# A change to a kernel

A Trainium2 kernel in Tile. Each change is traced through the code before it is run; then its result is given, and at the end why.

## The inputs

From the reference program:

~~~python
D_MODEL = 1024
BATCH = 1
SEQ = 512
DEPTH = 1
PLE_DIM = 256
MIX_WIDTH = D_MODEL
ATTN_WIDTH = MIX_WIDTH // 2
SGU_WIDTH = MIX_WIDTH - ATTN_WIDTH
HEAD_DIM = 64
N_ATTN_HEADS = ATTN_WIDTH // HEAD_DIM
N_SGU_GROUPS = 4
SGU_GROUP_DIM = SGU_WIDTH // N_SGU_GROUPS
SGU_CHUNK = 128
DILATION_PAIRS = ((128, 1), (512, 4), (2048, 16))
QBLK = 128
D_FF = ((8 * D_MODEL + 3 * 256 - 1) // (3 * 256)) * 256
PROJ_COLS = 3 * ATTN_WIDTH + 2 * SGU_WIDTH
EPS = 1e-6
NEG = -1e30
DEPTH_2 = 2
N_MIXERS = 2
N_A_LAYERS = (DEPTH_2 + 1) // 2
N_B_LAYERS = DEPTH_2 // 2
Q_BLOCK = 128
SB_HEADS = 16
SB_HEAD_DIM = D_MODEL // SB_HEADS
DSA_HEADS = 16
DSA_LATENT = 128
DSA_V_DIM = D_MODEL // DSA_HEADS
IDX_HEADS = 8
IDX_DIM = 64
TOPK_MAX = 256
DSA_IN = DSA_HEADS * DSA_LATENT + DSA_LATENT + IDX_HEADS * IDX_DIM + IDX_DIM + IDX_HEADS
NUM_BUCKETS = 32
MAX_DISTANCE = 128
FFN_DIM = 2816
CONV_W = 3
RMS_EPS = 1e-6
NEG_2 = -1e30
_drawn_inputs = setup_inputs
def setup_inputs(seed=0):
    out = dict(first_inputs(seed))
    for name, value in second_inputs(seed + 1).items():
        if name != "x":
            out[name + "_2"] = value
    return out
def setup_inputs(seed=0):
    import zlib
    import numpy as np
    out = dict(_drawn_inputs(seed))
    spreads = {}
    factors = {'sgu_ln_g': 3.478,
     'sgu_ln_b': 6.822,
     'b_pe_gate': 8.0,
     'ada_b_2': 6.372,
     'norm_mix_2': 6.356,
     'norm_ffn_2': 4.896,
     'dsa_q_norm_2': 8.0,
     'dsa_k_norm_2': 8.0,
     'rel_bias_2': 5.067,
     'ffn_conv_b_2': 8.0}
    for name, (base, spread) in spreads.items():
        noise = np.random.default_rng([zlib.crc32(name.encode()), seed]).standard_normal(out[name].shape)
        drawn = base * np.exp(spread * noise) if base else spread * noise
        out[name] = __import__('jax').numpy.asarray(drawn.astype(out[name].dtype))
    for name, factor in factors.items():
        out[name] = (out[name] * factor).astype(out[name].dtype)
    return out
~~~

## The kernel

This version passes the check below. Parts that the changes do not touch are left out, as marked.

~~~python
# ... lines 1 to 3 stand in the diff
import concourse.tile as tile
from concourse import mybir
F32 = mybir.dt.float32
F32R = mybir.dt.float32r
BF16 = mybir.dt.bfloat16
AF = mybir.ActivationFunctionType
ALU = mybir.AluOpType
PSUM = bass.MemoryType.PSUM
P = 128
S = 512
NB = S // P
D = 1024
# ... lines 16 to 18 left out
EPS = 1e-6
NEG = -1e30
SENT = -3.0e38
# ... lines 22 to 28 stand in the diff
    ("ln_pre_mix", 8), ("sgu_ln_g", 1), ("attn_out_norm", 4), ("sgu_out_norm", 4),
    ("ln_post_mix", 8), ("ln_pre_ffn", 8), ("ln_post_ffn", 8), ("b_pe_gate", 8),
    ("norm_mix0", 8), ("norm_mix1", 8), ("norm_ffn0", 8), ("norm_ffn1", 8),
# ... lines 32 to 37 left out
def t5_buckets():
    out = []
    for n in range(S):
        if n < 16:
            out.append(n)
        else:
            v = 16 + int(math.log(n / 16) / math.log(128 / 16) * 16)
            out.append(min(v, 31))
    return out
class K:
# ... lines 48 to 52 left out
    def t(self, pool, shape, dt=F32, tag="t", bufs=None):
        self.n += 1
        return pool.tile(list(shape), dt, name=f"{tag}_{self.n}", tag=tag, bufs=bufs)
# ... lines 56 to 64 left out
    def matmul(self, *args, **kw):
        self.queue(self.nc.tensor.matmul(*args, **kw))
    def transpose(self, *args):
        self.queue(self.nc.tensor.transpose(*args))
    def unit(self, src, widths=(512, 512), eng=None):
        nc = self.nc
        n = sum(widths)
        raw = self.t(self.wp, [P, UNIT], F32, "raw", bufs=4)
        nc.sync.dma_start(raw[:, :n], src[:, :n])
        out, c = [], 0
        for w in widths:
            hi = self.t(self.wp, [P, 512], F32R, "whi", bufs=7)
            lo = self.t(self.wp, [P, 512], F32R, "wlo", bufs=7)
# ... lines 78 to 82 left out
    def mm3(self, out, wh, wl, xh, xl, start, stop):
        mm = self.matmul
        mm(out, wl, xh, start=start, stop=False)
        mm(out, wh, xh, start=False, stop=False)
        mm(out, wh, xl, start=False, stop=stop)
    def units(self, srcs):
        nc = self.nc
        raws, out = [], [[] for _ in srcs]
        for src in srcs:
            raws.append(self.t(self.wp, [P, UNIT], F32, "raw", bufs=4))
            nc.sync.dma_start(raws[-1], src)
        for j in range(2):
            for raw, o in zip(raws, out):
                hi = self.t(self.wp, [P, 512], F32R, "whi", bufs=7)
                lo = self.t(self.wp, [P, 512], F32R, "wlo", bufs=7)
# ... lines 98 to 103 left out
        for _ in self.slab_steps(pss, parts, xs, m, per, ks, n):
            pass
    def slab_steps(self, pss, parts, xs, m=P, per=4, ks=None, n=None):
        n = n or len(xs)
        pause = False
        for k in range(n) if ks is None else ks:
            xh, xl = xs[k]
            s = slice(k % per * m, k % per * m + m)
            for ps, w in zip(pss, parts):
# ... lines 113 to 115 left out
                hi, lo = w[k // per]
                self.mm3(ps, hi[:, s], lo[:, s], xh, xl, k == 0, k == n - 1)
    def tokmajor(self, pss, srcs, xs):
        for _ in self.tok_steps(pss, srcs, xs):
            pass
    def tok_steps(self, pss, srcs, xs):
        w = []
        for k in range(KD):
# ... lines 124 to 126 left out
            hi, lo = w[k % 2]
            for tb in range(NB):
                ts = slice(tb * P, (tb + 1) * P)
                self.mm3(pss[tb], xh[:, ts], xl[:, ts], hi, lo, k == 0, k == KD - 1)
                if (k, tb) != (KD - 1, NB - 1):
                    yield
    def bank(self, tag):
        return self.t(self.pp, [P, S], F32, tag, bufs=BANKS[tag])
    def any_ps(self):
        self.turn = (self.turn + 1) % 5
        return self.bank("sc" if self.turn > 2 else "mm")
    def mm_ps(self):
        return self.bank("mm")
# ... lines 140 to 146 stand in the diff
        if acc is None:
            return self.square(src, self.t(pool or self.sp, [P, S], F32, tag, bufs=1))
        (eng or self.nc.gpsimd).tensor_add(acc, acc, self.square(src))
        return acc
    def square(self, src, out=None):
        sq = self.t(self.sp, [P, S], F32, "sq", bufs=2) if out is None else out
        self.nc.scalar.activation(sq, src, AF.Square)
        return sq
    def rsqrt(self, x, tag="rc", bufs=3, scale=1.0, pool=None):
        nc = self.nc
        n = x.shape[-1]
        i = self.t(self.sp, [P, 16], mybir.dt.int32, "rsi", bufs=2)[:, :n]
        nc.vector.tensor_single_scalar(i, x.bitcast(mybir.dt.int32), 1, op=ALU.logical_shift_right)
        nc.vector.tensor_scalar(i, i, -1.0, float(0x5F3759DF), op0=ALU.mult, op1=ALU.add)
        y = i.bitcast(F32)
        t = self.t(self.sp, [P, 16], F32, "rst", bufs=2)[:, :n]
        for k in range(3):
            z = self.t(pool or self.sp, [P, n], F32, tag, bufs=bufs) if k == 2 else y
            nc.vector.tensor_mul(t, y, y)
            nc.vector.scalar_tensor_tensor(t, t, -0.5, x, op0=ALU.mult, op1=ALU.mult)
# ... lines 167 to 170 left out
    def stats(self, src, ones, out=None):
        rc = self.norm_cols(src, ones)
        return rc, self.norm_rows(rc, out)
    def norm_cols(self, src, ones):
        nc = self.nc
        pc = self.tr_ps()
        for tb in range(NB):
            self.matmul(pc[:, tb:tb + 1], src[:, tb * P:(tb + 1) * P], ones[:, 0:1], start=True, stop=True)
        ms = self.t(self.sp, [P, NB], F32, "ms", bufs=2)
        nc.vector.tensor_scalar(ms, pc[:, :NB], EPS, None, op0=ALU.add)
        rc = self.t(self.sp, [P, NB], F32, "rc", bufs=3)
        nc.gpsimd.tensor_tensor(rc, ms, self.mhalf[:, :NB], op=ALU.pow)
        return rc
    def norm_rows(self, rc, out=None):
        nc = self.nc
        pb = self.tr_ps()
        for tb in range(NB):
            self.matmul(pb[:, tb * P:(tb + 1) * P], rc[:, tb:tb + 1].to_broadcast([P, P]),
                             self.ident, start=True, stop=True)
        if out == "psum":
            return pb
        if out == "bc":
            R = self.t(self.cp, [P, D], F32, "bc", bufs=1)[:, :S]
        else:
            R = self.t(self.sp, [P, S], F32, "R", bufs=1) if out is None else out
        nc.vector.tensor_copy(R, pb)
        return R
    def split(self, src, i, kind="h", pool=None):
        pool = pool or self.xp
        hi = self.t(pool, [P, S], F32R, f"{kind}h{i}", bufs=1)
        lo = self.t(pool, [P, S], F32R, f"{kind}l{i}", bufs=1)
        self.nc.scalar.copy(hi, src)
        self.nc.vector.tensor_sub(lo, src, hi.bitcast(F32))
        return hi, lo
    def split_scaled(self, src, col, i, kind="h", pool=None):
        pool = pool or self.xp
        tags = (f"hl{2 * i}", f"hl{2 * i + 1}") if kind == "hl" else (f"{kind}h{i}", f"{kind}l{i}")
        hi, lo = (self.t(pool, [P, S], F32R, tag, bufs=1) for tag in tags)
        self.nc.scalar.activation(hi, src, AF.Copy, scale=col)
        self.nc.vector.scalar_tensor_tensor(lo, src, col, hi.bitcast(F32), op0=ALU.mult, op1=ALU.subtract)
        return hi, lo
    def col(self, name, i=0):
        c = COLS[name] + i
        return self.consts[:, c:c + 1]
    def build(self):
        tc, nc, a = self.tc, self.nc, self.a
        with ExitStack() as ctx:
            cp = ctx.enter_context(tc.tile_pool(name="const", bufs=1))
            self.wp = ctx.enter_context(tc.tile_pool(name="w", bufs=1))
            self.xp = ctx.enter_context(tc.tile_pool(name="x", bufs=1))
            self.sp = ctx.enter_context(tc.tile_pool(name="small", bufs=1))
            self.dp = ctx.enter_context(tc.tile_pool(name="dram", bufs=1, space=bass.MemoryType.DRAM))
            self.pp = ctx.enter_context(tc.tile_pool(name="banks", bufs=1, space=PSUM))
            self.cp = cp
            X = [self.t(self.xp, [P, S], F32, f"X{k}") for k in range(KD)]
# ... lines 226 to 242 left out
            row = self.t(cp, [P, D], F32, "bc", bufs=1)[:1]
# ... lines 244 to 251 left out
            X, M, R = self.mixer_a(X)
# ... lines 253 to 273 left out
    def mixer_a(self, X):
        tc, nc, a = self.tc, self.nc, self.a
        xs = []
        def take(k):
            if k:
                nc.sync.dma_start(X[k], a["x"][:, k])
            xs.append(self.split_scaled(X[k], self.col("ln_pre_mix", k), k))
            return xs[k]
        with ExitStack() as ctx:
            mp = ctx.enter_context(tc.tile_pool(name="mixa", bufs=1))
# ... lines 284 to 289 left out
            for k in range(KD):
                acc = self.add_square(acc, X[k])
            rc0, R0 = self.stats(acc, self.ones1k)
            pv = self.four()
# ... lines 294 to 301 stand in the diff
            nc.gpsimd.affine_select(wmT, wmT, pattern=[[0, 4], [1, P]], compare_op=ALU.is_ge, fill=0.0,
                                    base=0, channel_multiplier=-1)
            bsr = self.t(pm2, [1, 512], F32, "bsr")
# ... lines 305 to 310 left out
            for tb in range(NB):
                z = self.t(pm2, [P, 512], F32, f"z{tb}")
                nc.scalar.activation(z, pz[tb], AF.Gelu_apprx_tanh, scale=rc0[:, tb:tb + 1])
                for g in range(4):
                    st = self.t(pm2, [P, 6], F32, "bnst", bufs=4)
                    nc.vector.bn_stats(st, z[:, g * P:(g + 1) * P])
                    nc.vector.bn_aggr(mv[:, tb * 4 + g, :], st)
                zt.append(z)
# ... lines 319 to 333 left out
            sacc, ms = None, [None] * 8
            for g in range(4):
                pu = self.mm_ps()
# ... lines 337 to 341 left out
                for tb in range(NB):
                    self.matmul(pmx[:, tb * P:(tb + 1) * P], zt[tb][:, g * P:(g + 1) * P], wmT[:, g, :],
                                     start=True, stop=True)
                m = self.t(pm2, [P, S], F32, "m", bufs=2)
                nc.vector.scalar_tensor_tensor(m.rearrange("p (b i) -> p b i", b=NB),
                                               pmx.rearrange("p (b i) -> p b i", b=NB), self.col("sgu_ln_g"),
                                               RB[:, g:g + 1, :].to_broadcast([P, NB, P]), op0=ALU.mult, op1=ALU.add)
                nc.vector.tensor_mul(u, u, m)
                ms[4 + g] = self.split_scaled(u, self.col("sgu_out_norm", g), 4 + g, "m", mp)
                sacc = self.add_square(sacc, u, mp, "sacc")
            dist, base = self.dilated_bias(pm2, mp)
            gctx.close()
# ... lines 354 to 360 stand in the diff
                if j == 0:
                    self.stack_q(qs[i % 2], ps, -0.125, R0)
                else:
# ... lines 364 to 370 stand in the diff
                ps = self.sc_ps()
                self.stacked(ps, qs[h // 2 % 2], ks[h // 2], h % 2, qb)
                sb = self.t(at, [P, S], F32, "sb", bufs=2)
                nm = self.t(at, [P, 1], F32, "nm", bufs=3)
# ... lines 375 to 388 stand in the diff
                for j in (1, 0):
# ... lines 390 to 404 stand in the diff
                    yield
# ... lines 406 to 412 stand in the diff
                pss.append(self.mm_ps())
                self.slabs(pss[-1:], [self.unit(a["w_out"][n][:, :512], (512,))], ms[:4])
                if n == 0:
                    rc = self.norm_cols(aacc, self.ones512)
                if n == 1:
                    Ra = self.norm_rows(rc, self.t(mp, [P, S], F32, "sacc", bufs=1))
            for n in range(8):
                if n < 3:
                    ps = pss[n]
                else:
                    ps = self.mm_ps()
                    self.slabs([ps], [self.unit(a["w_out"][n][:, :512], (512,))], ms[:4])
                m = self.t(at, [P, S], F32, "sb", bufs=2)
                nc.vector.tensor_mul(m, ps, Ra)
                nc.vector.tensor_add(M[n], M[n], m)
                macc = self.add_square(macc, M[n], eng=nc.vector if n == 7 else None)
                if n:
                    nc.scalar.mul(M[n - 1], M[n - 1], self.col("ln_post_mix", n - 1))
# ... lines 431 to 457 stand in the diff
            pass
        self.order(False)
    def stack_q(self, out, src, scale, R=None):
        nc = self.nc
        if R is not None:
            f = self.t(self.sp, [P, S], F32, "sq", bufs=2)
            nc.vector.scalar_tensor_tensor(f, src, scale, R, op0=ALU.mult, op1=ALU.mult)
            src, scale = f, 1.0
# ... lines 466 to 471 stand in the diff
        nc = self.nc
        k = self.t(pool, [P, 2, 2, S], F32R, "k", bufs=2)
        if R is not None:
            f = self.t(self.sp, [P, S], F32, "sq", bufs=2)
            nc.vector.tensor_mul(f, src, R)
            src = f
# ... lines 478 to 484 stand in the diff
        n = max((qb + 1) * P, 256)
        for j in (1, 0):
            self.matmul(ps[:, :n], q[:, h, qb * P:(qb + 1) * P], k[:, h % k.shape[1], j, :n], start=j == 1, stop=stop and j == 0)
    def post(self, X, M, R, k):
        self.nc.vector.tensor_mul(M[k], M[k], R)
        self.nc.vector.tensor_add(X[k], X[k], M[k])
    def dilated_bias(self, pool, keep):
# ... lines 492 to 507 left out
        nc.vector.tensor_scalar(base, cnt, 0.0, 1e30, op0=ALU.is_equal, op1=ALU.mult)
        for c in (2, 3):
            nc.vector.tensor_scalar(t2, cnt, float(c), -math.log(c), op0=ALU.is_equal, op1=ALU.mult)
            nc.vector.tensor_add(base, base, t2)
        nc.gpsimd.affine_select(base, base, pattern=[[-1, S]], compare_op=ALU.is_ge, fill=1e30,
                                base=S - P, channel_multiplier=1)
# ... lines 514 to 545 stand in the diff
        with tc.tile_pool(name="ffn", bufs=1) as fp:
            ps = self.four()
            w = self.units([a["w_gate_up"][i] for i in range(4)])
            for k in range(KD):
                self.post(X, M, R, k)
                xs.append(self.split_scaled(X[k], self.col("ln_pre_ffn", k), k))
            self.slabs(ps, w, xs)
            for k in range(KD):
                acc = self.add_square(acc, X[k])
            _, R = self.stats(acc, self.ones1k)
            self.ada = (step for l in range(2) for step in self.ada_steps(l))
            hs = []
            for n in range(KF):
                if n > 1:
                    for j in range(2):
                        ps.append(self.any_ps())
# ... lines 562 to 573 left out
            for k in range(2):
                e = self.t(self.sp, [P, S], F32, "sq", bufs=2)
                nc.scalar.dma_start(e, a["p"][:, k])
                hi = self.t(fp, [P, S], F32R, "g", bufs=2)
                lo = self.t(fp, [P, S], F32R, "u", bufs=2)
# ... lines 579 to 588 left out
            _, R = self.stats(macc, self.ones1k, out="psum")
            E = []
            for n in range(8):
# ... lines 592 to 594 left out
                hi, lo = w[n % 4 // 2]
# ... lines 596 to 622 left out
        ps = self.any_ps()
# ... lines 624 to 631 left out
        for _ in range(n):
            next(self.ada, None)
    def dots(self, jobs):
        nc, raw = self.nc, None
        for i, (src, row, out) in enumerate(jobs):
# ... lines 637 to 641 left out
    def ada_steps(self, l):
# ... lines 643 to 655 left out
        for _ in range(3):
            yield
        pt = self.tr_ps()
# ... lines 659 to 681 left out
    def enter(self, X, b, ws):
# ... lines 683 to 685 left out
        self.slabs(pss, w, self.xd, ks=range(0, 2))
        rc = self.norm_cols(self.acc, self.ones1k)
        self.slabs(pss, w, self.xd, ks=range(2, 3))
        R = self.norm_rows(rc)
        self.slabs(pss, w, self.xd, ks=range(3, KD))
# ... lines 691 to 698 left out
        def operand(pool, tag):
            xs = []
            for k in range(KD):
                hi = self.t(self.xp, [P, S], F32R, f"hh{k}", bufs=1)
                lo = self.t(self.xp, [P, S], F32R, f"hl{k}", bufs=1)
# ... lines 704 to 711 left out
    def project(self, X, src, ms, l, gate, b):
        state = {}
        def start(k):
            if not state:
                state.update(ps=[self.mm_ps() for _ in range(3)], w=self.units([src[i] for i in range(3)]), k=0)
            for j in range(state["k"], k):
                yield from self.slab_steps(state["ps"], state["w"], ms, ks=[j], n=KD)
                yield
            state["k"] = k
        def early():
            yield from start(KD - 2)
            state["ps"].append(self.sc_ps())
            state["w"].append(self.unit(src[3]))
            yield from self.slab_steps(state["ps"][3:], state["w"][3:], ms, ks=range(KD - 2), n=KD)
            yield
            yield from start(KD - 1)
        def rest():
            self.begin()
            ps, w = state["ps"], state["w"]
            self.slabs(ps, w, ms, ks=range(state["k"], KD))
            for n in range(KD):
                if not ps:
                    ps = [self.mm_ps()]
                    self.slabs(ps, [self.unit(src[n])], ms)
                self.residual(X, n, ps.pop(0), l, gate, b)
        return early, rest
    def mixer_sb(self, X):
        tc, nc, a = self.tc, self.nc, self.a
        with tc.tile_pool(name="sb", bufs=1) as mp:
# ... lines 741 to 743 left out
            nc.vector.tensor_copy(identb, self.ident)
            dmask = self.t(mp, [P, S], F32, "keep", bufs=2)[:, :P]
            nc.vector.memset(dmask, 0.0)
            nc.gpsimd.affine_select(dmask, dmask, pattern=[[-1, P]], compare_op=ALU.is_gt, fill=NEG, base=0, channel_multiplier=1)
            dmaskb = self.t(mp, [P, P], BF16, "dmaskb")
# ... lines 749 to 755 stand in the diff
                    self.stack_q(qs[i % 2], src, 0.125)
                else:
                    ks[i] = self.stack_k(mp, src)
            xs = operand(mp, lambda k: f"mh{k}" if k < 6 else f"ml{k - 6}")
            for i in range(2):
                for j in range(2):
                    take(i, j, slab(2 * i + j))
# ... lines 763 to 769 stand in the diff
                ps = self.sc_ps()
                self.stacked(ps, qs[h // 2 % 2], ks[h // 2], h % 2, qb, False)
# ... lines 772 to 797 stand in the diff
                        pq = self.mm_ps()
                        yield from self.slab_steps([pq], [self.unit(w[8 + 2 * i + j])], xs)
                        take(i, j, pq)
                        yield
                yield from early()
# ... lines 803 to 809 stand in the diff
        with tc.tile_pool(name="ffn", bufs=1) as fp:
            w = a["ffn_w_up"][l]
# ... lines 812 to 815 left out
            hs = []
            for n in range(KF):
                ys = []
                for j in range(2):
# ... lines 820 to 828 left out
                    nc.scalar.activation(y, ps, AF.Identity, bias=cc[:, 3, f:f + 1], scale=tap[2])
                    for d in (1, 2):
                        nc.vector.scalar_tensor_tensor(y[:, d:], ps[:, :S - d], tap[2 - d], y[:, d:], op0=ALU.mult, op1=ALU.add)
                    ys.append(y)
# ... lines 833 to 835 left out
                hs.append(self.split(g, n, "H", fp))
            self.begin()
            for n in range(8):
                ps = self.down(a["ffn_w_down"][l, n], hs)
                self.step(2)
                self.residual(X, n, ps, l, 5, 2 * l + 2)
    def mixer_dsa(self, X):
        tc, nc, a = self.tc, self.nc, self.a
        with ExitStack() as ctx:
            Tw = self.Tw
            mp = ctx.enter_context(tc.tile_pool(name="dsa", bufs=1))
            w = a["dsa_w_in"]
# ... lines 848 to 855 stand in the diff
                    nc.vector.scalar_tensor_tensor(q[other, h, :], u[hs], bias[hs], q[hs, h, :].bitcast(F32),
                                                   op0=ALU.add, op1=ALU.subtract)
                return q
# ... lines 859 to 870 stand in the diff
                if h == 0:
                    nc.vector.tensor_sub(ki[hs, 0, 1, :], pk[0:64], ki[hs, 0, 0, :].bitcast(F32))
                else:
                    nc.scalar.copy(ki[hs, 0, 1, :], ki[0:64, 0, 1, :].bitcast(F32))
            wiT = self.t(mp, [P, S], F32, "Th", bufs=2)[:IH]
            nc.scalar.mul(wiT, pk[64:72], IH ** -0.5)
            pw = self.tr_ps()
            for qb in range(NB):
                self.transpose(pw[:, qb * IH:(qb + 1) * IH], wiT[:, qb * P:(qb + 1) * P], self.ident[:IH, :IH])
            wi = self.t(mp, [P, NB, IH], F32, "wi")
            nc.vector.tensor_copy(wi, pw[:, :NB * IH].rearrange("p (b h) -> p b h", b=NB))
            work, left = [None] * NB, {}
            def index(qb, h):
                L = (qb + 1) * P
                if h == 0:
                    work[qb] = self.t(mp, [P, L], F32, f"isc{qb}")
# ... lines 887 to 893 stand in the diff
                else:
                    nc.vector.scalar_tensor_tensor(isc[:, :L], r[:, :L], wi[:, qb, h:h + 1], isc[:, :L],
                                                   op0=ALU.mult, op1=ALU.add)
                if h == IH - 1:
                    nc.gpsimd.affine_select(isc[:, L - P:L], isc[:, L - P:L], pattern=[[-1, P]], compare_op=ALU.is_ge,
                                            fill=NEG, base=0, channel_multiplier=1)
                    left[qb] = TOPK // 8
            def rounds(n):
                for _ in range(n):
# ... lines 903 to 908 left out
                    L = (qb + 1) * P
                    m8 = self.t(mp, [P, 8], F32, "m8", bufs=8)
                    nc.vector.max(m8, work[qb][:, :L])
                    nc.vector.match_replace(work[qb][:, :L], m8, work[qb][:, :L], SENT)
            ones32 = self.t(mp, [P, 32], F32, "ones32")
            nc.vector.memset(ones32, 1.0 / DH / 8)
            Q, rq = [], []
# ... lines 916 to 921 left out
            def norms(h, n=4):
                rows = self.t(self.sp, [P, S], F32, "R", bufs=1)
                for j in range(n):
                    sq = self.square(Q[h - n + 1 + j])
# ... lines 926 to 931 left out
                pt = self.sc_ps()
# ... lines 933 to 936 left out
                r_ = self.rsqrt(ms_.rearrange("p b j -> p (b j)"), f"rq{h}", 1, 128.0 ** -0.5, mp)
                neg = self.t(mp, [P, NB * n], F32, f"rn{h}")
                nc.vector.tensor_scalar(neg, r_, -1.0, None, op0=ALU.mult)
                inv = self.t(mp, [P, NB * n], F32, f"ri{h}")
                nc.vector.reciprocal(inv, r_)
                for j in range(n):
                    rq.append([x.rearrange("p (b j) -> p b j", b=NB)[:, :, j] for x in (r_, neg, inv)])
            V = []
            def ahead():
                norm = iter(())
                for h in range(5):
                    if h == 4:
                        wu = self.unit(a["dsa_w_uv"])
                    for _ in query(h):
                        yield
                        next(norm, None)
                    yield
                    if h == 2:
                        sq = self.square(lat)
# ... lines 956 to 974 stand in the diff
                    for _ in query(h):
                        yield
                        next(norm, None)
                    yield
# ... lines 979 to 982 left out
            nc.scalar.copy(lh, lat)
            nc.vector.tensor_sub(ll, lat, lh.bitcast(F32))
            kn, steps = [], ahead()
            self.order(True)
            for _ in range(6):
                next(steps)
            n = 0
            for qb in (3, 2, 1):
                for h in range(IH):
                    index(qb, h)
                    next(steps)
                    n += 1
                    rounds(n % 2)
            for _ in steps:
# ... lines 997 to 1001 left out
            pick = [None] * NB
            for qb in range(NB):
                L = (qb + 1) * P
                if qb == 0:
                    pk_ = self.t(mp, [P, L], F32, "pick0")
                    nc.vector.memset(pk_, 0.0)
                else:
                    pk_ = work[qb]
                    nc.vector.tensor_scalar(pk_[:, :L], work[qb][:, :L], SENT, NEG, op0=ALU.not_equal, op1=ALU.mult)
                nc.gpsimd.affine_select(pk_[:, L - P:L], pk_[:, L - P:L], pattern=[[-1, P]], compare_op=ALU.is_ge,
# ... lines 1012 to 1043 stand in the diff
                for h in range(10, 16):
                    for _ in query(h):
                        yield
                        next(norm, None)
                    yield
                    if h in (11, 13, 15):
                        norm = norms(h, 4 if h == 11 else 2)
                for _ in early():
# ... lines 1052 to 1064 stand in the diff
            v = b[min(max(x - P + 1, 0), S - 1)]
            if runs and runs[-1][0] == v:
                runs[-1][2] = x + 1
            else:
                runs.append([v, x, x + 1])
        for v, x0, x1 in runs:
            nc.gpsimd.tensor_copy(row[:, x0:x1], rb[:, v:v + 1].to_broadcast([DH, x1 - x0]))
        self.Tw = self.dp.tile([DH, 1024], F32, name="Tw", tag="Tw")
        nc.gpsimd.dma_start(self.Tw, row)
def lay_out(i):
    import numpy as np
# ... lines 1076 to 1083 left out
    def pairs(a, b):
# ... lines 1085 to 1116 left out
    sb, ds, up = i["sb_w_in_2"][0], i["dsa_w_in_2"][0], i["ffn_w_up_2"]
# ... lines 1118 to 1134 left out
def kernel(_stop=99, **inputs):
# ... lines 1136 to 1149 left out
~~~

## The check

Each version is built for the chip and then run in the instruction-level simulator with its race detector on. The run must end, and the outputs must be finite and agree with the reference within bounds. A version can fail by a data race, a semaphore race, a deadlock, NaN or inf, wrong values, a read of memory that it has not written, or a refusal by the build. The simulator fills memory that was never written with NaN and refuses most reads of bytes that still belong to an earlier tile. Tile gives a tile its slot at its first write; tiles of one tag take their slots in the order in which the code first writes them, while other ready work may be reordered; a deadlock over slots is found when the kernel is built. The race detector takes semaphore waits and drains, with what follows from them, as order. Queue order serves between TensorE's matmuls and transposes, except in the row-tile case below; on another engine it does not order a compute instruction's write after an earlier compute instruction's read, whatever the distance. It also counts as data races, when nothing orders them, two engines on one PSUM bank and 32-partition quadrant, reads included; two matmuls from different row tiles of one tiling mode into one bank and quadrant; and two Pool instructions in which different Q7 cores both read or both write the same 16 partitions, the cores being counted from each operand's start partition. A wait on an engine's compute instruction covers its earlier compute instructions. Most reads of SBUF or PSUM bytes last written under another tensor's name are refused, padding included.

## Change 1, to the kernel above

~~~diff
--- before.py
+++ after.py
@@ -1,3 +1,4 @@
+import itertools
 import math
 from contextlib import ExitStack
 import concourse.bass as bass
@@ -22,7 +23,7 @@
 TOPK = 128
 AH, SBH, DH, IH = 8, 16, 16, 8
 UNIT = 1024
-BANKS = {"mm": 3, "sc": 2, "po": 1}
+BANKS = {"mm": 3, "sc": 2, "tt": 2, "po": 1}
 COLS = {}
 _n = 0
 for _name, _w in (
@@ -140,7 +141,7 @@
     def sc_ps(self):
         return self.bank("sc")
     def tr_ps(self):
-        return self.t(self.pp, [P, 2, S], F32, "tt", bufs=1)[:, 0, :]
+        return self.bank("tt")
     def four(self):
         return [self.bank("mm"), self.bank("mm"), self.bank("mm"), self.bank("po")]
     def add_square(self, acc, src, pool=None, tag="acc", eng=None):
@@ -294,8 +295,15 @@
             self.tokmajor(pv, [w0[8 + i] for i in range(4)], xs)
             V = []
             for tb in range(NB):
-                v = self.t(mp, [P, 512], F32, f"v{tb}")
-                nc.scalar.activation(v, pv[tb], AF.Copy, scale=rc0[:, tb:tb + 1])
+                c = rc0[:, tb:tb + 1]
+                if tb == NB - 1:
+                    v = self.t(mp, [P, 512], F32, f"v{tb}")
+                    nc.scalar.activation(v, pv[tb], AF.Copy, scale=c)
+                else:
+                    v = self.t(mp, [P, AH, P], F32R, f"v{tb}")
+                    src = pv[tb].rearrange("p (h d) -> p h d", d=64)
+                    nc.scalar.activation(v[:, :, :64], src, AF.Copy, scale=c)
+                    nc.vector.scalar_tensor_tensor(v[:, :, 64:], src, c, v[:, :, :64].bitcast(F32), op0=ALU.mult, op1=ALU.subtract)
                 V.append(v)
             wmT = self.t(pm2, [P, 4, P], F32, "wmT")
             nc.scalar.dma_start(wmT, a["wsT"])
@@ -354,7 +362,7 @@
             at = ctx.enter_context(tc.tile_pool(name="atta", bufs=1))
             qs = [self.t(at, [P, 2, S], F32R, f"qs{b}") for b in range(2)]
             self.rel_bias(at)
-            aacc, ks = [None], {}
+            aacc, ks, o = [None], {}, [None]
             def project(i, j):
                 ps = self.mm_ps()
                 yield from self.slab_steps([ps], [self.unit(w0[12 + 2 * i + j])], xs)
@@ -364,7 +372,7 @@
                     ks[i] = self.stack_k(at, ps, R0)
             bias = {}
             def block(h, qb):
-                if qb == 0:
+                if qb == NB - 1:
                     bias[h] = self.t(at, [P, S], F32, "Bt", bufs=1)
                     nc.vector.scalar_tensor_tensor(bias[h], dist, 2.0 ** (-8.0 * (h + 1.0) / AH), base, op0=ALU.mult, op1=ALU.add)
                 L = (qb + 1) * P
@@ -375,14 +383,18 @@
                 nc.vector.tensor_tensor_reduce(sb[:, :L], ps[:, :L], bias[h][:, S - L:], scale=1.0,
                                                scalar=3.0e38, op0=ALU.add, op1=ALU.min, accum_out=nm)
                 return self.softmax(at, sb, nm, L, -1.0)
-            def av(i, A):
-                o, tr, mul = self.av(at, A, lambda kb, h: V[kb][:, (2 * i + h) * 64:(2 * i + h + 1) * 64], nc.scalar.copy)
+            def av(h, A):
+                out, tr, mul = self.av(at, A, V, h, nc.scalar.copy)
                 def end():
-                    if i < 2:
-                        ms[i] = self.split_scaled(o, self.col("attn_out_norm", i), i, "m", mp)
-                    else:
-                        ms[i] = self.split_scaled(o, self.col("attn_out_norm", i), i, "hl")
-                    aacc[0] = self.add_square(aacc[0], o)
+                    i, hs = h // 2, slice(h % 2 * 64, h % 2 * 64 + 64)
+                    if h % 2 == 0:
+                        o[0] = self.t(at, [P, S], F32, "o", bufs=1)
+                    nc.scalar.copy(o[0][hs], out[64:])
+                    nc.vector.tensor_add(o[0][hs], o[0][hs], out[:64])
+                    if h % 2 == 0:
+                        return
+                    ms[i] = self.split_scaled(o[0], self.col("attn_out_norm", i), i, *(("m", mp) if i < 2 else ("hl",)))
+                    aacc[0] = self.add_square(aacc[0], o[0])
                 return tr, mul, end
             M, macc = [], None
             def filler():
@@ -390,15 +402,15 @@
                     yield from project(1, j)
                     yield
                 rc = self.norm_cols(sacc, self.ones512)
-                for i in (2, 3):
-                    for j in (1, 0):
-                        yield from project(i, j)
-                        if i == 2 and j == 1:
-                            Rs = self.norm_rows(rc, self.t(mp, [P, S], F32, "sacc", bufs=1))
-                        yield
                 for n in range(8):
+                    if n in (2, 4):
+                        for j in (1, 0):
+                            yield from project(n // 2 + 1, j)
+                            yield
                     ps = self.mm_ps()
                     yield from self.slab_steps([ps], [self.unit(a["w_out"][n][:, 512:], (512,))], ms[4:])
+                    if n == 0:
+                        Rs = self.norm_rows(rc, self.t(mp, [P, S], F32, "sacc", bufs=1))
                     m = self.t(self.xp, [P, S], F32, f"hh{n}", bufs=1)
                     nc.vector.tensor_mul(m, ps, Rs)
                     M.append(m)
@@ -406,7 +418,7 @@
             for j in (1, 0):
                 for _ in project(0, j):
                     pass
-            self.attend(AH // 2, block, av, filler(), (18, 16, 14, 12, 12), 8)
+            self.attend(AH, block, av, filler(), (13, 9, 9, 8, 9, 8, 6, 5, 5), 8)
             aacc = aacc[0]
             pss = []
             for n in range(3):
@@ -431,27 +443,28 @@
             nc.scalar.mul(M[7], M[7], self.col("ln_post_mix", 7))
         _, R = self.stats(macc, self.ones1k, out="bc")
         return X, M, R
-    def attend(self, pairs, block, av, filler, budget, ahead=0):
-        A = None
+    def attend(self, heads, block, av, filler, budget, ahead=0):
+        A, KB = None, (0, 1, 3, 2)
         self.order(True)
         for _ in range(ahead):
             next(filler, None)
-        for i in range(-1, pairs):
-            nxt, n = [[], []], budget[i + 1]
-            share = (0, 2, 3, 4, 5, 6, 7, 8, 9)
-            if i >= 0:
-                tr, mul, end = av(i, A)
-            for s in range(8):
-                if i + 1 < pairs:
-                    nxt[s // NB].append(block(2 * i + 2 + s // NB, s % NB))
-                if i >= 0 and s % 2:
-                    tr(s // 2)
-                    if s > 1:
-                        mul(s // 2 - 1)
-                for _ in range(share[s + 1] * n // share[8] - share[s] * n // share[8]):
-                    next(filler, None)
-            if i >= 0:
-                mul(NB - 1)
+        for h in range(-1, heads):
+            nxt, n = [None] * NB, budget[h + 1]
+            if h >= 0:
+                tr, mul, end = av(h, A)
+            for j in range(NB):
+                if h + 1 < heads:
+                    nxt[NB - 1 - j] = block(h + 1, NB - 1 - j)
+                if h >= 0:
+                    tr(KB[j])
+                m = (j + 1) * n // NB - j * n // NB
+                for i in range(m + 1):
+                    if i == m and h >= 0 and j:
+                        mul(KB[j - 1])
+                    if i < m:
+                        next(filler, None)
+            if h >= 0:
+                mul(KB[-1])
                 end()
             A = nxt
         for _ in filler:
@@ -466,6 +479,9 @@
         for h in range(2):
             hs, other = slice(h * 64, h * 64 + 64), slice(64 - h * 64, 128 - h * 64)
             nc.scalar.activation(out[hs, h, :], src[hs], AF.Copy, scale=scale)
+            if R is not None:
+                nc.gpsimd.tensor_sub(out[other, h, :], src[hs], out[hs, h, :].bitcast(F32))
+                continue
             nc.vector.scalar_tensor_tensor(out[other, h, :], src[hs], scale, out[hs, h, :].bitcast(F32),
                                            op0=ALU.mult, op1=ALU.subtract)
     def stack_k(self, pool, src, R=None):
@@ -478,7 +494,7 @@
         for h in range(2):
             hs, other = slice(h * 64, h * 64 + 64), slice(64 - h * 64, 128 - h * 64)
             nc.scalar.copy(k[hs, h, 0, :], src[hs])
-            nc.vector.tensor_sub(k[hs, h, 1, :], src[hs], k[hs, h, 0, :].bitcast(F32))
+            (nc.vector if R is None else nc.gpsimd).tensor_sub(k[hs, h, 1, :], src[hs], k[hs, h, 0, :].bitcast(F32))
             nc.sync.dma_start(k[other, h].bitcast(F32), k[hs, h].bitcast(F32))
         return k
     def stacked(self, ps, q, k, h, qb, stop=True):
@@ -514,32 +530,51 @@
         return dist, base
     def softmax(self, pool, sb, nm, L, sign):
         nc = self.nc
-        e = self.t(pool, [P, L], F32, f"A{L}", bufs=4)
+        e = self.t(pool, [P, L], F32, f"A{L}", bufs=1 + L // 300)
         den = self.t(pool, [P, 1], F32, "den", bufs=3)
         nc.scalar.activation(e, sb[:, :L], AF.Exp, bias=nm, scale=sign, accum_out=den)
         rd = self.t(pool, [P, 1], F32, "rd", bufs=2)
         nc.vector.reciprocal(rd, den)
         nc.vector.tensor_scalar(e, e, rd, None, op0=ALU.mult)
         return e
-    def av(self, pool, A, V, copy):
+    def av(self, pool, A, V, h, copy):
         nc = self.nc
         out, at = self.bank("po"), {}
         def tr(kb):
             n = S - kb * P
-            pt = self.t(self.pp, [P, 2, S], F32, "tt", bufs=1)
-            for h in range(2):
-                for qb in range(kb, NB):
-                    self.transpose(pt[:, h, (qb - kb) * P:(qb - kb + 1) * P], A[h][qb][:, kb * P:(kb + 1) * P], self.ident)
-            at[kb] = self.t(pool, [P, 2, S], F32, "AT", bufs=2)
-            if copy is None:
-                nc.vector.tensor_copy(at[kb][:, 0, :n], pt[:, 0, :n])
-                nc.scalar.copy(at[kb][:, 1, :n], pt[:, 1, :n])
-            else:
-                copy(at[kb][:, :, :n], pt[:, :, :n])
+            pt = self.bank("tt")
+            for qb in range(kb, NB):
+                self.transpose(pt[:, (qb - kb) * P:(qb - kb + 1) * P], A[qb][:, kb * P:(kb + 1) * P], self.ident)
+            hi = self.t(pool, [P, S], F32R, "ATh", bufs=2)
+            if kb == NB - 1:
+                copy(hi[:, :n].bitcast(F32), pt[:, :n])
+                at[kb] = hi.bitcast(F32)
+                return
+            lo = self.t(pool, [P, S], F32R, "ATl", bufs=2)
+            copy(hi[:, :n], pt[:, :n])
+            nc.vector.tensor_sub(lo[:, :n], pt[:, :n], hi[:, :n].bitcast(F32))
+            at[kb] = hi, lo
         def mul(kb):
-            for h in range(2):
-                self.matmul(out[h * 64:h * 64 + 64, kb * P:], V(kb, h), at[kb][:, h, :S - kb * P], start=kb == 0, stop=kb == NB - 1)
+            if kb == NB - 1:
+                self.matmul(out[:64, kb * P:], V[kb][:, h * 64:h * 64 + 64], at[kb][:, :P], start=False, stop=False)
+                return
+            for j in range(2):
+                self.matmul(out[:, kb * P:], V[kb][:, h, :], at[kb][j][:, :S - kb * P], start=kb + j == 0, stop=kb + j == NB - 1)
         return out, tr, mul
+    def put_v(self, v, tb, half, ps):
+        nc = self.nc
+        if tb == NB - 1:
+            nc.scalar.copy(v[:, half * 512:(half + 1) * 512], ps)
+            return
+        hs, ps = slice(half * 8, half * 8 + 8), ps.rearrange("p (h d) -> p h d", d=64)
+        nc.scalar.copy(v[:, hs, :64], ps)
+        nc.vector.tensor_sub(v[:, hs, 64:], ps, v[:, hs, :64].bitcast(F32))
+    def gather(self, out, h, m):
+        nc, (hi, lo), hs = self.nc, m, slice(h % 2 * 64, h % 2 * 64 + 64)
+        nc.scalar.copy(hi[hs], out[:64])
+        t = self.t(self.sp, [P, S], F32, "sq", bufs=2)
+        nc.vector.tensor_sub(t[hs], out[:64], hi[hs].bitcast(F32))
+        nc.vector.tensor_add(lo[hs], t[hs], out[64:])
     def ffn_a(self, X, M, R):
         tc, nc, a = self.tc, self.nc, self.a
         acc, xs = None, []
@@ -749,7 +784,7 @@
             nc.vector.tensor_copy(dmaskb, dmask)
             zero = self.t(mp, [P, 1], F32, "zero")
             nc.vector.memset(zero, 0.0)
-            V = [self.t(mp, [P, 1024], F32, f"v{tb}") for tb in range(NB)]
+            V = [self.t(mp, [P, 16, P], F32R, f"v{tb}") if tb < NB - 1 else self.t(mp, [P, 1024], F32, f"v{tb}") for tb in range(NB)]
             qs, ks = [self.t(mp, [P, 2, S], F32R, f"qs{b}") for b in range(2)], {}
             def take(i, j, src):
                 if j == 0:
@@ -763,7 +798,7 @@
             def values(half, pv):
                 yield from self.tok_steps(pv, [w[4 * half + i] for i in range(4)], xs)
                 for tb in range(NB):
-                    nc.scalar.copy(V[tb][:, half * 512:(half + 1) * 512], pv[tb])
+                    self.put_v(V[tb], tb, half, pv[tb])
             ms = []
             def block(h, qb):
                 L = (qb + 1) * P
@@ -772,26 +807,26 @@
                 self.matmul(ps[:, L - P:L], identb, dmaskb, start=False, stop=True)
                 keep = self.t(mp, [P, S], F32, "keep", bufs=2)
                 nc.scalar.activation(keep[:, :L], ps[:, :L], AF.Sigmoid, scale=-1.0)
-                beta = self.t(mp, [P, L], F32, f"A{L}", bufs=4)
+                beta = self.t(mp, [P, L], F32, f"A{L}", bufs=1 + L // 300)
                 nc.scalar.activation(beta, ps[:, :L], AF.Sigmoid)
                 nc.vector.tensor_tensor_scan(keep[:, :L][:, ::-1], keep[:, :L][:, ::-1], zero.to_broadcast([P, L]), 1.0,
                                              op0=ALU.mult, op1=ALU.add)
                 nc.gpsimd.tensor_mul(beta[:, :L - 1], beta[:, :L - 1], keep[:, 1:L])
                 return beta
-            def av(i, A):
-                o, tr, mul = self.av(mp, A, lambda kb, h: V[kb][:, (2 * i + h) * 64:(2 * i + h + 1) * 64], None if i == 7 else nc.vector.tensor_copy)
+            def av(h, A):
+                out, tr, mul = self.av(mp, A, V, h, nc.vector.tensor_copy if False else nc.scalar.copy)
                 def end():
-                    if i < 6:
-                        ms.append(self.split(o, i, "m", mp))
-                        return
-                    m = self.t(mp, [P, 2, 2, S], F32R, "k", bufs=2)
-                    nc.scalar.copy(m[:, 0, 0, :], o)
-                    nc.vector.tensor_sub(m[:, 0, 1, :], o, m[:, 0, 0, :].bitcast(F32))
-                    ms.append((m[:, 0, 0, :], m[:, 0, 1, :]))
+                    if h % 2 == 0:
+                        i = h // 2
+                        if i < 6:
+                            ms.append([self.t(mp, [P, S], F32R, f"m{x}{i}") for x in "hl"])
+                        else:
+                            m = self.t(mp, [P, 2, 2, S], F32R, "k", bufs=2)
+                            ms.append([m[:, 0, j, :] for j in range(2)])
+                    self.gather(out, h, ms[-1])
                 return tr, mul, end
             def filler():
-                tt = self.t(self.pp, [P, 2, S], F32, "tt", bufs=1)
-                yield from values(1, [tt[:, 0, :], tt[:, 1, :], self.bank("po"), self.mm_ps()])
+                yield from values(1, [self.bank("tt"), self.bank("tt"), self.bank("po"), self.mm_ps()])
                 yield
                 for i in range(2, 8):
                     for j in (1, 0):
@@ -803,7 +838,7 @@
             for _ in values(0, [self.mm_ps(), self.mm_ps(), self.mm_ps(), self.sc_ps()]):
                 pass
             early, rest = self.project(X, a["sb_w_out"], ms, 0, 2, 1)
-            self.attend(SBH // 2, block, av, filler(), (38, 16, 16, 16, 16, 16, 13, 10, 12))
+            self.attend(SBH, block, av, filler(), (34, 4, 7, 7, 8, 8, 8, 8, 8, 8, 8, 8, 8, 8, 8, 8, 9))
             rest()
     def ffn_conv(self, X, l):
         tc, nc, a = self.tc, self.nc, self.a
@@ -848,8 +883,11 @@
             slab, operand = self.enter(X, 2, [w[i] for i in range(4)])
             xs = operand(mp, lambda k: f"q{8 + k}")
             lat = slab(0, self.t(mp, [P, S], F32, "q13"))
+            both = []
             def index_query(i, u, bias):
-                q = self.t(mp, [P, 2, S], F32R, f"v{i}")
+                if i % 2 == 0:
+                    both.append(self.t(mp, [P, 2, 2, S], F32R, f"v{i // 2}"))
+                q = both[-1][:, i % 2]
                 for h in range(2):
                     hs, other = slice(h * 64, h * 64 + 64), slice(64 - h * 64, 128 - h * 64)
                     nc.scalar.activation(q[hs, h, :], u[hs], AF.Identity, bias=bias[hs])
@@ -859,12 +897,12 @@
             qi = [index_query(i, *slab(1 + i, raw=True)) for i in range(3)]
             pq = self.mm_ps()
             self.slabs([pq], [self.unit(w[4])], xs)
-            q = self.t(mp, [P, 2, S], F32R, "v3")
+            q = both[-1][:, 1]
             self.stack_q(q, pq, 1.0)
             qi.append(q)
             pk = self.mm_ps()
             self.slabs([pk[:72]], [self.unit(w[5], (288, 288))], xs, m=72)
-            ki = self.t(mp, [P, 1, 2, S], F32R, "AT", bufs=2)
+            ki = self.t(mp, [P, 1, 2, S], F32R, "v3")
             for h in range(2):
                 hs = slice(h * 64, h * 64 + 64)
                 nc.scalar.copy(ki[hs, 0, 0, :], pk[0:64])
@@ -887,7 +925,7 @@
                 isc = work[qb]
                 ps = self.sc_ps()
                 self.stacked(ps, qi[h // 2], ki, h % 2, qb)
-                r = self.t(mp, [P, S], F32, "sb", bufs=2)
+                r = self.t(mp, [P, S], F32, "sb", bufs=4)
                 nc.scalar.activation(r[:, :L], ps[:, :L], AF.Relu)
                 if h == 0:
                     nc.vector.tensor_scalar(isc[:, :L], r[:, :L], wi[:, qb, 0:1], None, op0=ALU.mult)
@@ -956,19 +994,18 @@
                     if h == 3:
                         rc = self.norm_cols(sq, self.ones128)
                         norm = norms(3)
-                Rk = self.norm_rows(rc, self.t(mp, [P, S], F32, "bm", bufs=2))
+                Rk = self.norm_rows(rc, self.t(mp, [P, S], F32, "sb", bufs=4))
                 gg = self.t(mp, [P, 1], F32, "gg")
                 nc.vector.tensor_mul(gg, self.col("dsa_q_norm"), self.col("dsa_k_norm"))
                 kn.append(self.t(mp, [P, S], F32, "kn"))
                 nc.vector.scalar_tensor_tensor(kn[0], lat, gg, Rk, op0=ALU.mult, op1=ALU.mult)
-                for tb in range(NB):
-                    V.append(self.t(mp, [P, 1024], F32, f"v{tb}"))
+                V.extend([self.t(mp, [P, 16, P], F32R, f"v{tb}") if tb < NB - 1 else self.t(mp, [P, 1024], F32, f"v{tb}") for tb in range(NB)])
                 for half in range(2):
                     for tb in range(NB):
                         ts = slice(tb * P, (tb + 1) * P)
                         ps = self.mm_ps()
                         self.mm3(ps, lh[:, ts], ll[:, ts], wu[half][0], wu[half][1], True, True)
-                        nc.scalar.copy(V[tb][:, half * 512:(half + 1) * 512], ps)
+                        self.put_v(V[tb], tb, half, ps)
                         yield
                         next(norm, None)
                 for h in range(5, 10):
@@ -1012,32 +1049,36 @@
                                         fill=NEG, base=0, channel_multiplier=1)
                 pick[qb] = pk_
             ms = []
-            Ts = {}
+            def biases():
+                for h in range(DH):
+                    th = self.t(mp, [P, S], F32, "Th", bufs=2)
+                    nc.sync.dma_start(th, bass.AP(tensor=Tw.tensor, offset=Tw.offset + h * 1024, ap=[[1, P], [1, S]]))
+                    for qb in reversed(range(NB)):
+                        L = (qb + 1) * P
+                        bm = self.t(mp, [P, S], F32, "sb", bufs=4)
+                        nc.scalar.activation(bm[:, :L], th[:, :L][:, ::-1], AF.Copy, scale=rq[h][2][:, qb:qb + 1])
+                        nc.gpsimd.tensor_add(bm[:, :L], bm[:, :L], pick[qb][:, :L])
+                        yield bm
+            bias = biases()
+            bms = [next(bias) for _ in range(2)]
             def block(h, qb):
-                if qb == 0:
-                    Ts[h] = self.t(mp, [P, S], F32, "Th", bufs=2)
-                    nc.sync.dma_start(Ts[h], bass.AP(tensor=Tw.tensor, offset=Tw.offset + h * 1024, ap=[[1, P], [1, S]]))
                 L = (qb + 1) * P
                 ps = self.sc_ps()
                 self.matmul(ps[:, :L], Q[h][:, qb * P:(qb + 1) * P], kn[:, :L], start=True, stop=True)
                 r, neg, inv = (x[:, qb:qb + 1] for x in rq[h])
-                bm = self.t(mp, [P, S], F32, "bm", bufs=2)
-                nc.scalar.activation(bm[:, :L], Ts[h][:, :L][:, ::-1], AF.Copy, scale=inv)
-                nc.gpsimd.tensor_add(bm[:, :L], bm[:, :L], pick[qb][:, :L])
-                sb = self.t(mp, [P, S], F32, "sb", bufs=2)
+                bm = bms.pop(0)
                 nm = self.t(mp, [P, 1], F32, "nm", bufs=4)
-                nc.vector.tensor_tensor_reduce(sb[:, :L], ps[:, :L], bm[:, :L], scale=1.0, scalar=SENT,
+                nc.vector.tensor_tensor_reduce(bm[:, :L], ps[:, :L], bm[:, :L], scale=1.0, scalar=SENT,
                                                op0=ALU.add, op1=ALU.max, accum_out=nm)
                 nc.vector.tensor_scalar(nm, nm, neg, None, op0=ALU.mult)
-                return self.softmax(mp, sb, nm, L, r)
-            def av(i, A):
-                o, tr, mul = self.av(mp, A, lambda kb, h: V[kb][:, (2 * i + h) * 64:(2 * i + h + 1) * 64], nc.scalar.copy)
+                bms.extend(itertools.islice(bias, 1))
+                return self.softmax(mp, bm, nm, L, r)
+            def av(h, A):
+                out, tr, mul = self.av(mp, A, V, h, nc.scalar.copy)
                 def end():
-                    hi = self.t(mp, [P, S], F32R, f"q{2 * i}")
-                    lo = self.t(mp, [P, S], F32R, f"q{2 * i + 1}")
-                    nc.scalar.copy(hi, o)
-                    nc.vector.tensor_sub(lo, o, hi.bitcast(F32))
-                    ms.append((hi, lo))
+                    if h % 2 == 0:
+                        ms.append([self.t(mp, [P, S], F32R, f"q{h + j}") for j in range(2)])
+                    self.gather(out, h, ms[-1])
                 return tr, mul, end
             def filler():
                 norm = iter(())
@@ -1052,13 +1093,13 @@
                     yield
                     next(norm, None)
             early, rest = self.project(X, a["dsa_w_out"], ms, 1, 2, 3)
-            self.attend(DH // 2, block, av, filler(), (8, 8, 8, 9, 9, 8, 8, 8, 7))
+            self.attend(DH, block, av, filler(), (5, 5, 5, 5, 5, 5, 5, 5, 5, 5, 5, 5, 5, 5, 5, 5, 5))
             rest()
     def rel_bias(self, pool):
         nc, a = self.nc, self.a
         rb = self.t(self.cp, [DH, 32], F32, "rb")
         nc.gpsimd.dma_start(rb, a["rel_bias"])
-        row = self.t(pool, [P, 2, S], F32, "AT", bufs=2).rearrange("p a b -> p (a b)")[:DH]
+        row = self.t(pool, [P, 2, 2, S], F32R, "k", bufs=2)[:, 0].rearrange("p a b -> p (a b)")[:DH].bitcast(F32)
         b = t5_buckets()
         runs = []
         for x in range(1024):
~~~

### Trace

1. Hunks in order.
   - An `itertools` import is added.
   - `BANKS` gains "tt": 2, and `tr_ps` becomes `bank("tt")`.
   - mixer_a's V[0..2] become [P, 8, 128] F32R (hi then lo); V[3] is unchanged.
   - `aacc, ks, o`, and the bias is now built at qb == 3.
   - `av` and `end` in mixer_a go per head, with a new "o" tile.
   - mixer_a's `filler` interleaves `project(2)`, `project(3)` with the eight w_out units; Rs moves into n == 0.
   - `attend` goes per head, with new budgets.
   - `stack_q` and `stack_k` subtract on gpsimd when R is given.
   - A{L} slots become 1 + L // 300; "AT" becomes "ATh"/"ATl".
   - `put_v` and `gather` are new.
   - mixer_sb: V shapes, `gather`, filler banks, budget.
   - mixer_dsa: v tags paired, ki under "v3", "sb" with 4 slots, bias generator.
   - rel_bias: `row` moves from "AT" to "k".

2. PSUM. Banks are 3 + 2 + 2 + 1 = 8 of 2 KiB, the 8 that the Trainium skill gives a partition. Previously "tt" was one two-bank tile, so the total is unchanged.

3. The accumulation group in `av`. `KB` is (0, 1, 3, 2). kb=0, j=0 has start=True over out[:, 0:512]. kb=1 adds to 128:512. kb=3 is an fp32 matmul on out[:64, 384:] with both flags false. kb=2, j=1 has `kb + j == NB - 1`, so it stops, and kb=1 never reaches 3. Rows 0-63 hold hi(V)·A plus the last block, rows 64-127 hold lo(V)·A, and `gather` adds the two halves. The numbers come out.

4. Operand legality in `gather` and mixer_a's `end`. `tensor_sub(t[hs], out[:64], hi[hs])` has one PSUM and one SBUF input. The Trainium skill's cross-quadrant hang needs two SBUF tensor inputs, and its one-PSUM-input rule is met. `nc.gpsimd.tensor_sub(out[other, h, :], src[hs], ...)` runs only when R is given, where `src = f` is SBUF, so Pool does not touch PSUM.

5. A{L} slots: 1 for 128 and 256, 2 for 384 and 512. In a trip the new A512 and A384 take second slots. At j=2, block(h+1, 1) needs A256, whose readers tr(0) and tr(1) were issued at j=0 and j=1. At j=3, A128's only reader is tr(0). Nothing circular there. ATh: tr0, tr1, mul0, tr3, mul1, tr2, mul3, mul2 fits two slots.

6. mixer_sb's filler. `values` takes 32 calls (31 yields, then one); the budget for h=-1 is 34, so "tt" and "po" are free before tr(0) and mul(0). Assuming one yield between slab steps (that line is left out), take(2, 0) falls at call 48, in trip h=2 (46 to 52), and block(4) comes in trip 3. take(7, 0) falls at call 128, in trip 12, and block(14) in trip 13. ks[7], call 120, takes ks[5]'s slot, whose last block(11) was in trip 10. The order holds.

7. mixer_a's filler. Old order: project(1), then project(2) and project(3), then eight units writing M. New order: units n=0, 1, then project(2), units 2, 3, then project(3), units 4 to 7. Which slots do the M tiles take? `m = self.t(self.xp, [P, S], F32, f"hh{n}", bufs=1)`: pool x, tag hh0 for n=0. Who holds hh0? `xs.append(self.split_scaled(X[k], self.col("ln_pre_mix", k), k))`, kind "h", pool defaulting to `self.xp`, gives tags "hh0" and "hl0". So M[0] has the one slot of xs[0]'s hi half.

8. Is xs still read after M[0]? `project` does `self.slab_steps([ps], [self.unit(w0[12 + 2 * i + j])], xs)` over all eight xs, reading xh = xs[0][0] in hh0. project(2, 1) is called at n == 2, after M[0] and M[1]; project(3, ·) at n == 4, after M[0] to M[3]. Could the later xs be other tiles? No printed line rebinds xs. The tags also agree: ms[2] and ms[3] go to hl4 to hl7, at the ends of heads 5 and 7, which fits xs living there until project(3) ends. In the old order M[0] came after the last project, so this hold was not in its way.

9. What waits. M[0]'s first write, `nc.vector.tensor_mul(m, ps, Rs)`, needs xs[0]'s hi slot released, and the release depends on all its accessors, including project(3)'s matmuls. Can those matmuls run first? Each project takes a bank from `mm_ps()`, and "mm" has 3 slots, first written in code order.
   - n=0: ps in slot a, read by M[0]'s multiply, which waits on hh0.
   - n=1: ps in slot b, read by M[1]'s multiply, which waits on hh1 (xs[1] is also read by project(2) and project(3)).
   - project(2, 1) and (2, 0): slot c, freed each time by stack_k and stack_q.
   - n=2: ps in slot c, read by M[2]'s multiply, waiting on hh2.
   - n=3: no "mm" slot is free; all three wait on M multiplies.
   - project(3, 1): its "mm" tile comes after n=3's in the tag and cannot be written.
   
   So M[0] waits on project(3)'s reads of hh0, project(3) on a "mm" bank, and the bank on M[0], M[1] or M[2]. Reordering other ready work does not help, since a tag's first writes keep code order. `order(True)` can only add edges.

10. Is the hold real when the scheduler might place M[0] elsewhere? hh0 has bufs=1 and both requests are in `self.xp`, so there is one slot. It is a cycle on every schedule, over slots, and is found while building.

11. rel_bias. `row` is the first "k" tile, ks[0] the second, and ks[1] reuses row's slot after `nc.gpsimd.dma_start(self.Tw, row)`. That closes.

12. Pool neighbours. `stack_k` for h=1 now runs Pool at start partition 64, so cores 0-3 serve partitions 64-127, while full-height Pool operations such as the `pow` in `norm_cols` put cores 4-7 there. No printed wait orders the last `stack_q` subtraction of project(1, 0) before that `pow`. A race is possible, but only in the simulator, after a finished build.

13. mixer_dsa. Two biases are taken ahead, each block pops one and takes one, and "sb" has 4 slots. v0 to v2 have 8 KiB under both uses; v3 holds ki (4 KiB), then V[3] (4 KiB). No second cycle shows.

14. Weighing. Step 9 is certain on every schedule and met at build; step 12 is possible and would come later. Forecast: the build should stop with a slot deadlock in mixer_a, M's hh tiles against the xs still needed by project(2) and project(3), closed through the three "mm" banks.

Verdict before the run: it deadlocks (chance of passing: 5 in 100).

### Result

The version deadlocked.

~~~text
DeadlockException: Deadlock detected!
Tile ada_749_2705 (needed by I-2706, InstDMACopy from kernel.py::673) is waiting for a slot of tag 'ada' of pool 'w' (bufs=1); all of that tag's slots are held by ada_742_2667.
Tile hh0_263_1135 (needed by I-1136, InstTensorTensor from kernel.py::415) is waiting for a slot of tag 'hh0' of pool 'x' (bufs=1); all of that tag's slots are held by hh0_31_123.
Tile hh1_288_1200 (needed by I-1201, InstTensorTensor from kernel.py::415) is waiting for a slot of tag 'hh1' of pool 'x' (bufs=1); all of that tag's slots are held by hh1_38_150.
Tile Bt_410_1553 (needed by I-1554, InstTensorScalarPtr from kernel.py::377) is waiting for a slot of tag 'Bt' of pool 'atta' (bufs=1); all of that tag's slots are held by Bt_362_1418.
Tile mm_395_1509 (needed by I-1516, InstMatmult from kernel.py::67) is waiting for a slot of tag 'mm' of pool 'banks' (bufs=3); all of that tag's slots are held by mm_251_1097, mm_264_1137, mm_373_1450.
Tile hh2_394_1507 (needed by I-1508, InstTensorTensor from kernel.py::415) is waiting for a slot of tag 'hh2' of pool 'x' (bufs=1); all of that tag's slots are held by hh2_40_167.
Tile whi_583_2028 (needed by I-2030, InstTensorCopy from kernel.py::79) is waiting for a slot of tag 'whi' of pool 'w' (bufs=7); all of that tag's slots are held by whi_397_1512, whi_423_1584, whi_425_1588, whi_471_1723, whi_473_1727, whi_516_1853, whi_547_1933.
Tile raw_630_2194 (needed by I-2195, InstDMACopy from kernel.py::74) is waiting for a slot of tag 'raw' of pool 'w' (bufs=4); all of that tag's slots are held by raw_582_2026, raw_604_2092, raw_617_2140, raw_624_2168.
If the tiles on a line above must be live at the same time, raise bufs= for their tag or give some of them another tag.
  line 1186, in kernel: with tile.TileContext(nc) as tc:
~~~

## Trying a fix

Steps 7 to 9 found it. hh0_263, hh1_288 and hh2_394 are M[0] to M[2]; hh0_31, hh1_38 and hh2_40 are the xs halves. mm_251, mm_264 and mm_373 are the banks of units 0 to 2, and mm_395 is unit 3's. The projections must precede the first M.

~~~diff
--- before.py
+++ after.py
@@ -403,9 +403,9 @@
                     yield
                 rc = self.norm_cols(sacc, self.ones512)
+                for i in (2, 3):
+                    for j in (1, 0):
+                        yield from project(i, j)
+                        yield
                 for n in range(8):
-                    if n in (2, 4):
-                        for j in (1, 0):
-                            yield from project(n // 2 + 1, j)
-                            yield
                     ps = self.mm_ps()
                     yield from self.slab_steps([ps], [self.unit(a["w_out"][n][:, 512:], (512,))], ms[4:])
~~~

M then starts after the last read of xs. With one yield between slab steps, likely, the calls still total 80: stack_q refills qs[0] at call 32, after block(1), and qs[1] at 48, after block(3), both before blocks 4 and 6. ks[2] and ks[3] come inside heads 1 and 3 and wait for their last blocks without holding a bank. The main risk is hidden so far: step 12's Pool subtractions from partition 64 beside full-height Pool instructions. Chance of passing: 50 in 100.

The patched version read memory that it had not written, or went out of bounds.

~~~text
RuntimeError: Attempt to read data for sbuf tensor q10_3533_14164 (id: 2925) accessed memory that's potentially conflicting with
  - q10_3040_12771 (line 56, 
~~~

### A second try, on top of the first

The deadlock is gone; another fault that it hid shows. The message, cut after "line 56,", names q10_3533, the hi half of ms[5]; q10_3040 is an earlier q10 tile, likely Q[10]. `end` appends ms[5] at head 10, `gather` fills rows 0-63 then and rows 64-127 only at head 11. With the likely yield between slab steps, the queries take 48 calls and k of `early` three from 49 + 3k, so k=5 takes 64 to 66. The changed budget of fives reaches 65 inside trip 11, before its `end`. k=6, calls 73 to 75, likewise precedes `end(13)`. A repair must allow at most 63 calls through trip 11 and 72 through trip 13. mixer_sb reaches k=5 at 144 and k=6 at 153, in trips 14 and 15, so its budget stands.

~~~diff
--- before.py
+++ after.py
@@ -1094,5 +1094,5 @@
                     next(norm, None)
             early, rest = self.project(X, a["dsa_w_out"], ms, 1, 2, 3)
-            self.attend(DH, block, av, filler(), (5, 5, 5, 5, 5, 5, 5, 5, 5, 5, 5, 5, 5, 5, 5, 5, 5))
+            self.attend(DH, block, av, filler(), (5, 5, 5, 5, 5, 5, 5, 5, 5, 5, 5, 5, 3, 4, 4, 2, 2))
             rest()
     def rel_bias(self, pool):
~~~

Calls now reach 63 after trip 11, 67 after 12 and 71 after 13, so k=5 follows end(11) and k=6 follows end(13); the total of 75 matches the count. Queries keep their places, and the last norms still has 13 or more calls before rq[14] is needed. The bank from sc_ps is still taken at call 67, in trip 12. Left are the yields in left-out lines and the Pool race of step 12. Chance of passing: 66 in 100.

The patched version passed the check.

The pass bears out the partial read of ms[5], not the exact call count, which rests on left-out yields. The patched version was not run on a chip. The patch cures the fault by placing the calls: on the likely count, trips 11 to 13 run four filler calls fewer and trips 14 and 15 run four more. The first edit gave up interleaving projects and units. "A repair must allow at most 63 calls" is too strong: idle yields before `early` would serve too. So is "The projections must precede the first M": other tags for M, if they fit, would also break the cycle.

## Why change 1 failed

The first fault is settled by two build rules: first writes within one tag follow code order, as stated with the check, and a slot frees only after all accessors of its tile. Before the change both projects stood ahead of the first unit, so every reader of xs preceded M[0].

The second fault has another rule. Tile takes dependencies in the order in which the code writes them, so a read traced between two partial writes of a tile does not wait for the later one; the check then refuses the bytes that still belong to an earlier tile. Before the change mixer_dsa's `end` wrote both halves of the pair's rows and then ran `ms.append((hi, lo))`, so an entry in `ms` was whole. With `gather` it is whole only after the odd head, and only the place of the filler's calls keeps `early` behind that.

On a chip. The build stops while the instructions are being ordered, so no program exists and nothing reaches a chip.

The trace in hindsight. The forecast was right about the build. Step 9 decided it, on the tag clash of step 7 and the later reads of step 8.

The trace missed the second fault: step 6 counted mixer_sb's calls against its blocks, but neither it nor step 13 counted the reads of `ms` by `early` against `gather`.

Step 12 is false in "only in the simulator": that hazard of two Q7 cores is real on trn2. The patched version keeps the Pool subtractions and passed, so the race detector found no such race there.

Step 13 is false in "v0 to v2 have 8 KiB under both uses": the pairs take f"v{i // 2}", which is v0 and v1 only, and v2 is printed for V[2] alone.

Step 6 assumed the left-out yield; step 9's "can only add edges" guessed at `order`. The results settle neither.

To carry over. When a producer is moved ahead of other work, list the last reader of the tile whose slot it reuses, and count whether the banks it holds while waiting leave one for that reader. When a tile comes to be filled in two steps, check that every reader of the bytes that the second step writes is traced after it.
